# A change to a kernel

A Trainium2 kernel in raw Bass for eight cores. Each change is traced through the code before it is run; then its result is given, and at the end why.

## The inputs

From the reference program:

~~~python
D_MODEL = 1024
BATCH = 1
SEQ = 2048
DEPTH = 1
CHUNK = 64
HEAD_DIM = 64
ROPE_THETA = 10000.0
EPS = 1e-6
NEG_INF = -1e30
SWA_Q_HEADS = 8
SWA_KV_HEADS = 2
SWA_GROUP = SWA_Q_HEADS // SWA_KV_HEADS
SWA_WINDOW = 128
SWA_WINDOW_CHUNKS = SWA_WINDOW // CHUNK
SWA_Q_W = SWA_Q_HEADS * HEAD_DIM
SWA_KV_W = SWA_KV_HEADS * HEAD_DIM
SGU_GROUPS = 4
SGU_GROUP_WIDTH = 64
SGU_WIDTH = SGU_GROUPS * SGU_GROUP_WIDTH
SGU_BLOCK = 128
MEM_LEN = 256
MEM_HEADS = 4
MEM_WIDTH = MEM_HEADS * HEAD_DIM
N_BRANCHES = 3
D_FF = 4 * D_MODEL
IN_COLS = SWA_Q_W + 2 * SWA_KV_W + 2 * SGU_WIDTH + MEM_WIDTH
MIX_WIDTH = SWA_Q_W + SGU_WIDTH + MEM_WIDTH
IN_SPLITS = (SWA_Q_W, SWA_Q_W + SWA_KV_W, SWA_Q_W + 2 * SWA_KV_W,
             SWA_Q_W + 2 * SWA_KV_W + 2 * SGU_WIDTH)
kernel_name = 'hybrid_chunk_causal_gated_block'
_drawn_inputs = setup_inputs
def setup_inputs(seed: int = 0) -> dict:
    key = jax.random.key(seed)
    ks = jax.random.split(key, 24)
    f32 = jnp.float32
    nrm = lambda k, shp, scale: jax.random.normal(k, shp, f32) * scale
    gain = lambda k, shp: 1.0 + 0.02 * jax.random.normal(k, shp, f32)
    x = jax.random.normal(ks[0], (BATCH, SEQ, D_MODEL), f32)
    mem = jax.random.normal(ks[1], (BATCH, MEM_LEN, D_MODEL), f32)
    offset = jax.random.randint(ks[2], (BATCH,), 0, 65536, dtype=jnp.int32)
    positions = (offset[:, None] + jnp.arange(SEQ, dtype=jnp.int32)[None, :]).astype(jnp.int32)
    w_branch = jnp.concatenate([
        nrm(ks[13], (DEPTH, SWA_Q_W, D_MODEL), SWA_Q_W ** -0.5),
        nrm(ks[14], (DEPTH, SGU_WIDTH, D_MODEL), SGU_WIDTH ** -0.5),
        nrm(ks[15], (DEPTH, MEM_WIDTH, D_MODEL), MEM_WIDTH ** -0.5)], axis=1)
    return {
        'x': x,
        'mem': mem,
        'positions': positions,
        'attn_norm_g': gain(ks[3], (DEPTH, D_MODEL)),
        'w_in': nrm(ks[4], (DEPTH, D_MODEL, IN_COLS), D_MODEL ** -0.5),
        'swa_sinks': nrm(ks[5], (DEPTH, SWA_Q_HEADS), 1.0),
        'sgu_ln_g': gain(ks[6], (DEPTH, SGU_WIDTH)),
        'sgu_ln_b': nrm(ks[7], (DEPTH, SGU_WIDTH), 0.02),
        'sgu_w_s': nrm(ks[8], (DEPTH, SGU_GROUPS, SGU_BLOCK, SGU_BLOCK), SGU_BLOCK ** -0.5),
        'sgu_b_s': 1.0 + nrm(ks[9], (DEPTH, SGU_GROUPS, SGU_BLOCK), 0.1),
        'mem_norm_g': gain(ks[10], (DEPTH, D_MODEL)),
        'w_mem_kv': nrm(ks[11], (DEPTH, D_MODEL, 2 * MEM_WIDTH), D_MODEL ** -0.5),
        'w_gate': nrm(ks[12], (DEPTH, D_MODEL, N_BRANCHES * D_MODEL), D_MODEL ** -0.5),
        'b_gate': nrm(ks[16], (DEPTH, N_BRANCHES * D_MODEL), 0.02),
        'w_branch': w_branch,
        'w_out': nrm(ks[17], (DEPTH, D_MODEL, D_MODEL), D_MODEL ** -0.5),
        'ffn_norm_g': gain(ks[18], (DEPTH, D_MODEL)),
        'w_ff1': nrm(ks[19], (DEPTH, D_MODEL, D_FF), D_MODEL ** -0.5),
        'w_ff2': nrm(ks[20], (DEPTH, D_FF, D_MODEL), D_FF ** -0.5),
        'final_norm_g': gain(ks[21], (D_MODEL,)),
    }
def setup_inputs(seed=0):
    import zlib
    import numpy as np
    out = dict(_drawn_inputs(seed))
    spreads = {}
    factors = {'attn_norm_g': 4.737,
     'swa_sinks': 64.0,
     'sgu_ln_g': 22.508,
     'sgu_ln_b': 21.743,
     'mem_norm_g': 8.0,
     'b_gate': 8.0,
     'ffn_norm_g': 12.668,
     'final_norm_g': 7.593,
     'sgu_b_s': 3.725}
    for name, (base, spread) in spreads.items():
        noise = np.random.default_rng([zlib.crc32(name.encode()), seed]).standard_normal(out[name].shape)
        drawn = base * np.exp(spread * noise) if base else spread * noise
        out[name] = __import__('jax').numpy.asarray(drawn.astype(out[name].dtype))
    for name, factor in factors.items():
        out[name] = (out[name] * factor).astype(out[name].dtype)
    return out
~~~

## The kernel

This version passes the check below. Parts that the changes do not touch are left out, as marked.

~~~python
import concourse.bass as bass
from concourse import mybir
from contextlib import ExitStack
F32 = mybir.dt.float32
F32R = mybir.dt.float32r
I32 = mybir.dt.int32
ACT = mybir.ActivationFunctionType
ALU = mybir.AluOpType
AX = mybir.AxisListType
CORES = 8
P = 128
D = 1024
KC = D // P
SEQ = 2048
T = SEQ // CORES
CH = 64
HALO = CH
TH = HALO + T
# ... lines 19 to 26 left out
WINDOWS = (0, HALO, TH - P)
FIRST, TOGETHER = 4, 4
BLOCK = TH + TOGETHER * P
ATTEND = 0
Q_S, V_S, U_S, Z_S, QM_S = 4, 5, 6, 8, 10
PROJ, MEM_STRIPS, GATES, BRANCH, OUT, QUARTERS = 12, 4, 24, 8, 8, 4
# ... lines 33 to 35 left out
OUT0 = BRANCH0 + BRANCH
FF0 = OUT0 + OUT
STRIPS = FF0 + QUARTERS * 2 * KC
# ... lines 39 to 43 left out
C_BGATE = 32
C_SINK = 56
C_INVF, C_SIGN, C_HALFPI, C_MASK = 60, 61, 62, 63
GAINS = 64
C_BS = GAINS
C_LNG = C_BS + 2 * P
C_LNB = C_LNG + 256
C_WS = C_LNB + 256
C_ALL = C_WS + 4 * P
ST_MAX, ST_NEGM, ST_SINKEXP, ST_SUM, ST_RDEN = 0, 4, 8, 12, 16
ST_BN, ST_LN, ST_LNRSTD = 20, 32, 36
ST_MS, ST_RSTD, ST_MEM_MS, ST_MEM_RSTD, ST_Y_MS, ST_Y_RSTD = 40, 44, 48, 50, 52, 54
ST_X1_SUM, ST_R2, ST_Y_SUM = 56, 58, 60
ST_QSCALE = 48 + 16
TWO_PI_PARTS = (6.28125, 0.00193023681640625, 5.062669515609741e-06, 7.6936233e-09)
ROUND = 12582912.0
def build(nc, xw, memT, early, weights, small, gfin, yT):
    ctx = ExitStack()
    with ctx:
        def sb(name, shape, dt=F32):
            return ctx.enter_context(nc.sbuf_tensor(name, shape, dt))
        def sem(name):
            return ctx.enter_context(nc.semaphore(name))
        H = sb("H", [P, 2 * KC * TH], F32R)
# ... lines 68 to 74 stand in the diff
        XW = sb("XW", [P, GAINS + KC * BLOCK])
        mem_x = sb("mem_x", [P, KC * MEM])
        G = sb("G", [P, GATES * T])
        C = sb("C", [P, C_ALL - GAINS])
        HB = sb("HB", [P, GATES])
        EARLY = sb("EARLY", [P, TH + P], I32)
        POS, ident = EARLY[:, 0:TH], EARLY[:, TH:TH + P].bitcast(F32)
        ang, turns, COS, SIN = (sb(n, [P, TH]) for n in ("ang", "turns", "COS", "SIN"))
        x_rows, x_rstd_bc = sb("x_rows", [P, 3 * P]), sb("x_rstd_bc", [P, TH])
        mem_rows, mem_rstd_bc = sb("mem_rows", [P, MEM]), sb("mem_rstd_bc", [P, MEM])
        k_raw, k_rot, v_raw = sb("k_raw", [P, TH]), sb("k_rot", [P, TH]), sb("v_raw", [P, TH])
        z_raw, z_y, z_g = sb("z_raw", [P, 4 * T]), sb("z_y", [P, 4 * T]), sb("z_g", [P, 4 * T])
        qm = sb("qm", [P, 2 * T])
        KM, VM = sb("KM", [P, 2 * MEM]), sb("VM", [P, MT * 256])
        v_tok = sb("v_tok", [P, NCH * P])
        probsT, ff_rows = sb("probsT", [P, 1024]), sb("ff_rows", [P, 4 * T])
        st = sb("st", [P, 66])
        neg_sink = sb("neg_sink", [P, 4])
        mh, one = sb("mh", [P, 1]), sb("one", [P, 1])
        PS = ctx.enter_context(nc.psum_tensor("PS", [P, 8 * 512], F32))
        def bank(i, n=512, o=0):
            return PS[:, 512 * i + o:512 * i + o + n]
        blocks = XW[:, GAINS:GAINS + KC * BLOCK].rearrange("p (k c) -> p k c", c=BLOCK)
        col = lambda c, n=1: XW[:, c:c + n] if c < GAINS else C[:, c - GAINS:c - GAINS + n]
        f32 = lambda ap: ap.bitcast(F32)
        x_at = lambda k, t0=0: XW[:, GAINS + k * BLOCK + t0:GAINS + k * BLOCK + TH]
# ... lines 101 to 104 left out
        x_sq, mem_sq = G[:, 0:KC * TH], G[:, KC * TH:KC * TH + KC * MEM]
        term = [z_raw[:, 0:3 * T], z_y[:, 0:3 * T]]
        ln_v, mixed = q_rot[:, 0:NT, :], q_rot[:, 2:4, :]
        x1 = G[:, 0:KC * T]
        x2 = G[:, KC * T:2 * KC * T].rearrange("p (t c) -> p t c", t=NT)
        x1_tok = G[:, 2 * KC * T:3 * KC * T].rearrange("p (t c) -> p t c", t=NT)
        gain_row = mem_x[:, 0:D]
        probs = [mem_x[:, j * 1024:(j + 1) * 1024] for j in range(2)]
        low_side = [q_rot[:, j, :] for j in range(2)]
        summed = [q_raw[:, j, :] for j in range(2)]
        hid = [q_raw[:, 2 + j, :] for j in range(2)]
        warm = z_y[:, 0:T]
        scores = PS[:, 1024:2048].rearrange("p (c k) -> p c k", k=256)
        raw_loaded = [sem(f"raw_loaded{j}") for j in range(RAW_SLOTS)]
        first_loaded = [sem(f"first_loaded{k}") for k in range(KC)]
        mem_loaded = [sem(f"mem_loaded{j}") for j in range(2)]
        y_stored = [sem(f"y_stored{j}") for j in range(4)]
        gain_loaded = sem("gain_loaded")
        early_loaded, rest_loaded = (sem(n) for n in ("early_loaded", "rest_loaded"))
        names = """half_hi half_lo w_hi w_lo strip_done act_evicted dve_evicted setup hb_ready power_set warm_set
            x_hi h_ready x_squared x_sum x_stat x_ms x_rstd x_rows_ready x_spread x_rstd_ready
            mem_hi mem_ready mem_squared mem_sum mem_stat mem_ms mem_rstd mem_rows_ready mem_spread mem_rstd_ready
            angle_step angle trig rope_scaled q_scaled k_swapped k_step k_ready q_swapped q_step q_ready
            v_turned v_copied z_step z_y_ready z_tanh z_ready
# ... lines 129 to 135 stand in the diff
        def place(h):
            return 2 * (h % 2) + h // 2
        def acc(half, t):
            return bank(4 + 2 * half + t)
        ff1_strip = lambda q, j: FF0 + q * 2 * KC + j
        ff2_strip = lambda q, m: FF0 + q * 2 * KC + KC + m
        hidden = lambda q: (M_hi, M_lo) if q % 2 == 0 else (O_hi, O_lo)
        def dve_evictions(s):
            return s - V_S + 1 - (MEM0 - QM_S if s >= MEM0 else 0)
        y_part = lambda j: x2[:, j // 2, 512 * (j % 2):512 * (j % 2 + 1)]
        program = ctx.enter_context(nc.Block())
        @program.sync
        def _(sp):
            def load(s):
                if s >= FIRST + RAW_SLOTS:
                    sp.wait_ge(sig["w_lo"], s - RAW_SLOTS - FIRST + 1)
                sp.dma_start(RAW[s % RAW_SLOTS][:], weights[s - FIRST, :, :]).then_inc(raw_loaded[s % RAW_SLOTS], 16)
            half = KC * MEM // 2
            for k in range(KC):
                part = slice(GAINS + k * BLOCK if k else 0, GAINS + (k + 1) * BLOCK)
                sp.dma_start(XW[:, part], xw[:, part]).then_inc(first_loaded[k], 16)
            load(4)
            load(5)
            sp.dma_start(EARLY[:], early[:, :]).then_inc(early_loaded, 16)
            for s in range(6, 10):
                load(s)
            for j in range(2):
                part = slice(j * half, (j + 1) * half)
                sp.dma_start(mem_x[:, part], memT[:, part]).then_inc(mem_loaded[j], 16)
                load(10 + j)
            for s in range(12, FF0 + 4):
# ... lines 167 to 171 left out
            for s in range(FF0 + 4, STRIPS):
# ... lines 173 to 179 left out
        def _(pe):
            def product(s, k, out, hi, lo, start, stop, shared=False):
                w = slice(k * P, (k + 1) * P)
                wh, wl = W_hi[s % W_SLOTS][:, w], W_lo[s % W_SLOTS][:, w]
                pe.matmul(out, wh, hi, start=start, stop=False, skip_group_check=shared)
                pe.matmul(out, wh, lo, start=False, stop=False, skip_group_check=shared)
                return pe.matmul(out, wl, hi, start=False, stop=stop, skip_group_check=shared)
            def strip(s, out, src, pitch, first, width):
                pe.wait_ge(sig["w_lo"], s - HALVED + 1)
                for k in range(KC):
                    t = slice(k * pitch + first, k * pitch + first + width)
                    last = product(s, k, out, src[0][:, t], src[1][:, t], k == 0, k == KC - 1)
                last.then_inc(sig["strip_done"], 1)
# ... lines 193 to 201 left out
            def by_token(s, half, out, src, pitch, first, ready=None):
                pe.wait_ge(sig["w_lo"], s - HALVED + 1)
                for i in range(KC // 2):
                    k = half * KC // 2 + i
                    if ready:
                        pe.wait_ge(ready, k + 1)
                    w = slice(256 * i, 256 * (i + 1))
                    wh, wl = W_hi[s % W_SLOTS][:, w], W_lo[s % W_SLOTS][:, w]
                    for t in range(2):
                        tokens = slice(k * pitch + first + t * P, k * pitch + first + (t + 1) * P)
                        hi, lo = src[0][:, tokens], src[1][:, tokens]
# ... lines 213 to 216 left out
                last.then_inc(sig["strip_done"], 1)
# ... lines 218 to 223 left out
            def token_stat(src, out, starts, name):
                for j, t in enumerate(starts):
                    last = pe.matmul(out[:, j:j + 1], src[:, t:t + P], one[:], start=True, stop=True)
                last.then_inc(name, 1)
            H_both, M_both = (H_hi, H_lo), (M_hi, M_lo)
            def first_strips():
                for k in range(KC):
# ... lines 231 to 233 left out
                    for i in range(TOGETHER):
                        w = slice((k % 2 * TOGETHER + i) * P, (k % 2 * TOGETHER + i + 1) * P)
                        t = slice(k * TH + (HALO if i else 0), (k + 1) * TH)
# ... lines 237 to 240 left out
                    if k % 2:
                        last.then_inc(sig["strip_done"], 1)
            def proj(s):
                if s >= V_S:
                    bank_free(s)
                at, width = (0, TH) if s == V_S else (HALO, T)
                strip(s, bank(4 if s == Q_S else s % 2, width), H_both, TH, at, width)
# ... lines 248 to 266 left out
            for j in range(2):
                by_token(Z_S + j, j, bank(4), H_both, TH, HALO)
# ... lines 269 to 274 left out
            for j in range(2):
                by_token(MEM0 + j, j, bank(5), M_both, MEM, 0, sig["mem_ready"])
# ... lines 277 to 279 left out
            for s in range(MEM0 + 2, GATE0):
                bank_free(s)
                strip(s, bank(s % 2, MEM), M_both, MEM, 0, MEM)
            def swa_scores(n):
# ... lines 284 to 287 left out
                for c in (0, 2, 1, 3):
                    kv, pair = c // 2, c % 2
                    rows = slice(CH * kv, CH * kv + CH)
# ... lines 291 to 317 left out
            def mem_scores(t):
# ... lines 319 to 321 left out
                for h in range(4):
                    rows = slice(CH * (h % 2), CH * (h % 2) + CH)
# ... lines 324 to 342 left out
            for g in range(GATES):
# ... lines 344 to 353 left out
                for t in range(NT):
                    if g == 12 + ATTEND + 4 * t:
                        mem_scores(t)
                    if g == 15 + ATTEND + 4 * t:
                        mem_turn(t)
                    if g == 17 + ATTEND + 4 * t:
                        mem_pv(t)
                s = GATE0 + g
                bank_free(s)
                strip(s, bank(s % 2, T), H_both, TH, HALO, T)
            pe.wait_ge(sig["p_ready"], (NCH + NT))
            pe.wait_ge(sig["probsT_copied"], NCH + NT)
            for m in range(BRANCH):
                s, at = BRANCH0 + m, 1024 + 1024 * (m % 2)
                if m >= 2:
                    pe.wait_ge(sig["term_ready"], m - 1)
                pe.wait_ge(sig["w_lo"], s - HALVED + 1)
                for j, (k0, k1) in enumerate(((0, 4), (4, 6), (6, 8))):
                    if m == 0:
                        if j == 1:
                            pe.wait_ge(sig["sgu_ready"], 1)
                        else:
                            pe.wait_ge(sig["o_ready"], NCH if j == 0 else NCH + NT)
                    for k in range(k0, k1):
# ... lines 378 to 392 stand in the diff
                            pe.wait_ge(sig["w_lo"], s + j - HALVED + 1)
# ... lines 394 to 412 stand in the diff
                for j in range(KC):
# ... lines 414 to 426 stand in the diff
                for half in range(2):
                    for t in range(NT):
                        for j in range(4):
                            at = (4 * half + j) * T + t * P
                            last = turn(acc(half, t)[:, j * P:(j + 1) * P], x1[:, at:at + P])
                        last.then_inc(sig["x1_turned"], 1)
            def ff2(q):
                hi, lo = hidden(q)
                if q == 0:
                    pe.wait_ge(sig["x1_copied"], 4)
                def part(m, t):
                    s, half, pair = ff2_strip(q, m), m // 4, m % 4
                    wh, wl = W_hi[s % W_SLOTS], W_lo[s % W_SLOTS]
                    pe.wait_ge(sig["w_lo"], s - HALVED + 1)
                    for i in range(2):
                        k = 2 * pair + i
                        if half == 0 and t == 0:
                            pe.wait_ge(sig["hid_ready"], q * KC + k + 1)
                        tokens, cols = slice(k * T + t * P, k * T + (t + 1) * P), slice(512 * i, 512 * (i + 1))
                        begin, end = q == 0 and k == 0, q == QUARTERS - 1 and k == KC - 1
                        pe.matmul(acc(half, t), hi[:, tokens], wh[:, cols], start=begin, stop=False)
                        pe.matmul(acc(half, t), hi[:, tokens], wl[:, cols], start=False, stop=False)
                        last = pe.matmul(acc(half, t), lo[:, tokens], wh[:, cols], start=False, stop=end)
                    if t == 0 and q == QUARTERS - 1 and pair == 3:
                        last.then_inc(sig["first_done"], 1)
                    if t == 1:
                        last.then_inc(sig["strip_done"], 1)
# ... lines 454 to 464 left out
        def _(act):
            def split_hi(s):
# ... lines 467 to 469 left out
                act.wait_ge(sig["strip_done"], s - W_SLOTS + 1)
                act.activation(W_hi[s % W_SLOTS][:], RAW[s % RAW_SLOTS][:], ACT.Copy).then_inc(sig["w_hi"], 1)
            def mean_square(src, c, n, name):
                act.activation(st[:, c:c + n], src, ACT.Copy, scale=1.0 / D, bias=EPS).then_inc(name, 1)
            def mem_hi(k):
                t = slice(k * MEM, (k + 1) * MEM)
                if k % 4 == 0:
                    act.wait_ge(mem_loaded[k // 4], 16)
                act.activation(M_hi[:, t], mem_x[:, t], ACT.Copy, scale=col(C_GMEM + k)).then_inc(sig["mem_hi"], 1)
            def x_hi(k):
                t = slice(k * TH, (k + 1) * TH)
                act.wait_ge(first_loaded[k], 16)
                act.activation(H_hi[:, t], x_at(k), ACT.Copy, scale=col(C_GATTN + k)).then_inc(sig["x_hi"], 1)
            def half_hi(k):
                j, part = k // 2, slice(k % 2 * TOGETHER * P, (k % 2 + 1) * TOGETHER * P)
                act.activation(W_hi[j][:, part], first_w(k), ACT.Copy).then_inc(sig["half_hi"], 1)
            def evict(i):
                s = FIRST - 1 if i < TOGETHER else Q_S + i - TOGETHER
                act.wait_ge(sig["strip_done"], s + 1)
                dst = q_raw[:, i - 1, :] if i else k_raw[:]
                act.activation(dst, bank(i, T if i else TH), ACT.Copy).then_inc(sig["act_evicted"], 1)
            def evict_qm(j):
                act.wait_ge(sig["strip_done"], QM_S + j + 1)
                act.activation(qm[:, j * T:(j + 1) * T], bank((QM_S + j) % 2, T), ACT.Copy).then_inc(sig["act_evicted"], 1)
            def x_square(k):
                act.activation(x_sq[:, k * TH:(k + 1) * TH], x_at(k), ACT.Square).then_inc(sig["x_squared"], 1)
            def mem_squares(j):
                t = slice(2 * j * MEM, 2 * (j + 1) * MEM)
# ... lines 498 to 513 left out
            act.activation(HB[:], col(C_BGATE, GATES), ACT.Copy, scale=0.5).then_inc(sig["hb_ready"], 1)
# ... lines 515 to 519 left out
            act.activation(x_rstd_bc[:], bank(2, TH), ACT.Copy).then_inc(sig["x_rstd_ready"], 1)
# ... lines 521 to 532 left out
            act.activation(v_tok[:], bank(5), ACT.Copy).then_inc(sig["v_copied"], 1)
# ... lines 534 to 537 left out
            act.activation(SIN[:], ang[:], ACT.Sin, scale=col(C_SIGN)).then_inc(sig["trig"], 1)
            act.activation(turns[:], ang[:], ACT.Abs).then_inc(sig["trig"], 1)
            act.wait_ge(sig["trig"], 2)
            act.activation(COS[:], turns[:], ACT.Sin, bias=col(C_HALFPI), scale=-1.0).then_inc(sig["trig"], 1)
# ... lines 542 to 551 left out
            act.activation(mem_rstd_bc[:], bank(3, MEM), ACT.Copy).then_inc(sig["mem_rstd_ready"], 1)
# ... lines 553 to 555 left out
            def gelu_tanh():
                act.wait_ge(sig["z_y_ready"], 1)
                act.activation(z_y[:], z_y[:], ACT.Tanh, scale=GELU_S).then_inc(sig["z_tanh"], 1)
            def gate_slot(g):
                split_hi(GATE0 + g + W_SLOTS)
                act.wait_ge(sig["dve_evicted"], dve_evictions(GATE0 + g))
                act.activation(G3[:, g, :], gate_in[g % 2], ACT.Tanh, bias=HB[:, g:g + 1], scale=0.5)\
                    .then_inc(sig["gate_ready"], 1)
            def swa_exps(n):
                act.wait_ge(sig["neg_max"], n + 1)
                for c in range(4):
                    act.activation(probs[n % 2][:, c * P:(c + 1) * P], scores[:, c, 0:P], ACT.Exp, scale=SCALE,
# ... lines 568 to 572 left out
            def mem_exps(t):
                act.wait_ge(sig["neg_max"], NCH + t + 1)
                for c in range(4):
                    act.activation(probs[t % 2][:, c * MEM:(c + 1) * MEM], scores[:, c, :], ACT.Exp,
                                   scale=st[:, ST_QSCALE + t:ST_QSCALE + t + 1],
                                   bias=st[:, ST_NEGM + c:ST_NEGM + c + 1],
                                   accum_out=st[:, ST_SUM + c:ST_SUM + c + 1]).then_inc(sig["exp_done"], 1)
            def turned_copy(i, width):
                act.wait_ge(sig["turned"], i + 1)
                act.activation(probsT[:, 0:width], PS[:, 2048:2048 + width], ACT.Copy).then_inc(sig["probsT_copied"], 1)
            def head_major(tile, k0, n, t0, width):
                return tile[:].rearrange("p (k t) -> p k t", t=T)[:, k0:k0 + n, t0:t0 + width]
            def swa_o(n):
                act.wait_ge(sig["pv_done"], n + 1)
                act.activation(head_major(O_hi, 0, 4, n * CH, CH), bank(7, 256).rearrange("p (s c) -> p s c", c=CH),
                               ACT.Copy).then_inc(sig["o_hi"], 1)
            def mem_o(t):
                act.wait_ge(sig["pv_done"], NCH + t + 1)
                act.activation(head_major(O_hi, 6, 2, t * P, P), bank(7, 256).rearrange("p (s c) -> p s c", c=P),
                               ACT.Copy).then_inc(sig["o_hi"], 1)
            def sgu_o():
                act.wait_ge(sig["sgu_o"], 1)
                act.activation(O_hi[:, 4 * T:6 * T].rearrange("p (j t) -> p j t", t=T), mixed, ACT.Copy).then_inc(sig["sgu_hi"], 1)
            def square_x2(half):
                for t in range(NT):
                    i, c = 2 * half + t, ST_Y_SUM + 2 * t + half
                    act.wait_ge(sig["x2_ready"], i + 1)
                    if half == 0:
                        act.wait_ge(sig["x1_sum"], NT)
                    else:
                        act.wait_ge(sig["x2_sum"], i - 1)
                    act.activation(ff_rows[:, 512 * t:512 * (t + 1)], x2[:, t, 512 * half:512 * (half + 1)], ACT.Square,
                                   scale=1.0 / 32, accum_out=st[:, c:c + 1]).then_inc(sig["x2_sum"], 1)
            for g in range(GATES):
                if g == ATTEND:
                    swa_exps(0)
                gate_slot(g)
                for n in range(NCH):
                    if g == 3 * n + 2 + ATTEND:
                        turned_copy(n, 512)
                        swa_exps(n + 1) if n + 1 < NCH else mem_exps(0)
                    if g == 3 * n + 4 + ATTEND:
                        swa_o(n)
                if g == 3 + ATTEND:
                    gelu_tanh()
                if g == 14 + ATTEND:
                    sgu_o()
                for t in range(NT):
                    if g == 14 + ATTEND + 4 * t:
                        turned_copy(NCH + t, 1024)
                    if g == 15 + ATTEND + 4 * t and t + 1 < NT:
                        mem_exps(t + 1)
                    if g == 16 + ATTEND + 4 * t:
                        mem_o(t)
            for m in range(BRANCH):
                split_hi(BRANCH0 + m + W_SLOTS)
                if m < BRANCH - 1:
# ... lines 630 to 639 stand in the diff
            def ff1(q):
                hi = hidden(q)[0]
                for j in range(KC):
                    i = q * KC + j
                    act.wait_ge(sig["strip_done"], ff1_strip(q, j) + 1)
                    if i >= 2:
                        act.wait_ge(sig["ff1_evicted"], i - 1)
                    act.activation(low_side[i % 2], bank((i + 2) % 3, T, T), ACT.Copy).then_inc(sig["low_side"], 1)
                    split_hi(ff1_strip(q, j) + W_SLOTS)
                    act.wait_ge(sig["hid_sq"], i + 1)
                    act.activation(hi[:, j * T:(j + 1) * T], hid[i % 2], ACT.Copy).then_inc(sig["hid_hi"], 1)
                    if i in (4, 5):
                        for t in range(NT):
                            half = i - 4
                            act.wait_ge(sig["x1_turned"], 2 * half + t + 1)
                            act.activation(x1_tok[:, t, 512 * half:512 * (half + 1)], acc(half, t), ACT.Copy)\
                                .then_inc(sig["x1_copied"], 1)
                    if i in (6, 7):
                        t = i - 6
                        act.wait_ge(sig["x1_copied"], 4)
                        if t == 1:
                            act.wait_ge(sig["x1_sum"], 1)
                        act.activation(ff_rows[:], x1_tok[:, t, :], ACT.Square,
                                       accum_out=st[:, ST_X1_SUM + t:ST_X1_SUM + t + 1]).then_inc(sig["x1_sum"], 1)
# ... lines 664 to 672 left out
            act.activation(y_part(2), y_part(2), ACT.Copy, scale=st[:, ST_Y_RSTD + 1:ST_Y_RSTD + 2]).then_inc(sig["y_scaled"], 1)
# ... lines 674 to 676 left out
        def _(dve):
            def split_lo(s):
# ... lines 679 to 682 left out
                dve.tensor_tensor(lo[:], raw, f32(hi[:]), ALU.subtract).then_inc(sig["w_lo"], 1)
            def rows_of(dst, c, n, ready, name):
                dve.wait_ge(ready, 1)
                dve.tensor_copy(dst[:, 0:n * P].rearrange("p (t c) -> p t c", c=P),
                                st[:, c:c + n].unsqueeze(2).to_broadcast([P, n, P])).then_inc(name, 1)
            def mem_low(k):
                t = slice(k * MEM, (k + 1) * MEM)
                dve.wait_ge(sig["mem_hi"], k + 1)
                dve.scalar_tensor_tensor(M_lo[:, t], mem_x[:, t], col(C_GMEM + k), f32(M_hi[:, t]), ALU.mult, ALU.subtract)\
                    .then_inc(sig["mem_ready"], 1)
            def x_low(k):
                t = slice(k * TH, (k + 1) * TH)
                dve.wait_ge(sig["x_hi"], k + 1)
                dve.scalar_tensor_tensor(H_lo[:, t], x_at(k), col(C_GATTN + k), f32(H_hi[:, t]), ALU.mult, ALU.subtract)\
                    .then_inc(sig["h_ready"], 1)
            def half_lo(k):
                j, part = k // 2, slice(k % 2 * TOGETHER * P, (k % 2 + 1) * TOGETHER * P)
                dve.wait_ge(sig["half_hi"], k + 1)
                dve.tensor_tensor(W_lo[j][:, part], first_w(k), f32(W_hi[j][:, part]), ALU.subtract)\
                    .then_inc(sig["half_lo"], 1)
            def x_fold(i):
# ... lines 704 to 706 left out
                other = slice(TH, 2 * TH) if i == 3 else slice(2 * (i + 1) * TH, 2 * (i + 2) * TH)
                if i:
                    dve.wait_ge(sig["x_sum"], i)
                dve.tensor_tensor(x_sq[:, 0:n], x_sq[:, 0:n], x_sq[:, other], ALU.add).then_inc(sig["x_sum"], 1)
            def mem_fold(i):
# ... lines 712 to 715 left out
                dve.tensor_tensor(mem_sq[:, 0:n], mem_sq[:, 0:n], mem_sq[:, n:2 * n], ALU.add).then_inc(sig["mem_sum"], 1)
# ... lines 717 to 726 left out
            dve.tensor_scalar(neg_sink[:], col(C_SINK, 4), -1.0, None, ALU.mult).then_inc(sig["setup"], 1)
            def evict(s, dst, src, scale):
                dve.wait_ge(sig["strip_done"], s + 1)
                dve.tensor_tensor(dst, src, scale, ALU.mult).then_inc(sig["dve_evicted"], 1)
            own = x_rstd_bc[:, HALO:TH]
            chunked = lambda ap: ap.rearrange("p s (n c) -> p s n c", c=CH)
            over = lambda ap: ap[:, HALO:TH].unsqueeze(1).to_broadcast([P, 4, T])
            def angles(part):
                if part == 0:
                    dve.wait_ge(early_loaded, 16)
                    dve.tensor_scalar(ang[:], POS, col(C_INVF), None, ALU.mult).then_inc(sig["angle_step"], 1)
                    dve.wait_ge(sig["angle_step"], 1)
                    dve.tensor_scalar(turns[:], ang[:], 1.0 / 6.283185307179586, ROUND, ALU.mult, ALU.add)\
                        .then_inc(sig["angle_step"], 1)
                    dve.wait_ge(sig["angle_step"], 2)
                    dve.tensor_scalar(turns[:], turns[:], -ROUND, None, ALU.add).then_inc(sig["angle_step"], 1)
                for j in (2 * part, 2 * part + 1):
                    dve.wait_ge(sig["angle_step"], 3 + j)
                    dve.scalar_tensor_tensor(ang[:], turns[:], -TWO_PI_PARTS[j], ang[:], ALU.mult, ALU.add)\
# ... lines 746 to 749 left out
            def scale_angles():
                dve.wait_ge(sig["trig"], 3)
                dve.tensor_tensor(SIN[:], SIN[:], x_rstd_bc[:], ALU.mult).then_inc(sig["rope_scaled"], 1)
                dve.tensor_tensor(COS[:], COS[:], x_rstd_bc[:], ALU.mult).then_inc(sig["rope_scaled"], 1)
            def turn_keys():
                dve.wait_ge(sig["k_swapped"], 4 * 16)
                dve.wait_ge(sig["rope_scaled"], 2)
                dve.tensor_tensor(k_rot[:], k_rot[:], SIN[:], ALU.mult).then_inc(sig["k_step"], 1)
                dve.tensor_tensor(k_raw[:], k_raw[:], COS[:], ALU.mult).then_inc(sig["k_step"], 1)
                dve.wait_ge(sig["k_step"], 2)
                dve.tensor_tensor(k_rot[:], k_rot[:], k_raw[:], ALU.add).then_inc(sig["k_ready"], 1)
            def turn_queries(step):
                if step == 0:
                    dve.wait_ge(sig["q_swapped"], 4 * 16)
                    dve.wait_ge(sig["rope_scaled"], 2)
                    dve.tensor_tensor(q_rot, q_rot, over(SIN), ALU.mult).then_inc(sig["q_step"], 1)
                elif step == 1:
                    dve.tensor_tensor(q_raw, q_raw, over(COS), ALU.mult).then_inc(sig["q_step"], 1)
                else:
                    dve.wait_ge(sig["q_step"], 2)
                    dve.tensor_tensor(q_rope.rearrange("p n (s c) -> p s n c", c=CH), chunked(q_rot), chunked(q_raw), ALU.add).then_inc(sig["q_ready"], 1)
            def gelu_argument():
                dve.wait_ge(sig["dve_evicted"], QM_S - V_S)
                dve.scalar_tensor_tensor(z_y[:], z_raw[:], GELU_C, z_raw[:], ALU.mult, ALU.mult).then_inc(sig["z_step"], 1)
            def gelu_argument_rest():
                dve.wait_ge(sig["z_step"], 1)
                dve.scalar_tensor_tensor(z_y[:], z_y[:], 1.0, z_raw[:], ALU.add, ALU.mult).then_inc(sig["z_y_ready"], 1)
            def gelu_twice():
                dve.wait_ge(sig["z_tanh"], 1)
                dve.scalar_tensor_tensor(z_g[:], z_y[:], 1.0, z_raw[:], ALU.add, ALU.mult).then_inc(sig["z_ready"], 1)
# ... lines 780 to 785 left out
            def evict_tokens(s, dst, src, c):
                dve.wait_ge(sig["strip_done"], s + 2)
                for t in range(2):
                    cols = slice(256 * t, 256 * (t + 1))
                    dve.tensor_scalar(dst[:, cols], src[:, cols], st[:, c + t:c + t + 1], None, ALU.mult)\
                        .then_inc(sig["dve_evicted"], 1)
            for s in range(U_S, MEM0):
# ... lines 793 to 796 left out
                elif s == QM_S:
                    dve.tensor_scalar(st[:, ST_QSCALE:ST_QSCALE + NT], st[:, ST_RSTD + 1:ST_RSTD + 1 + NT], SCALE, None,
                                      ALU.mult).then_inc(sig["q_scaled"], 1)
# ... lines 800 to 815 left out
            for j in range(MEM_STRIPS):
                if j == 0:
                    dve.wait_ge(sig["strip_done"], MEM0 + 1)
# ... lines 819 to 834 left out
            def swa_head(n):
                dve.wait_ge(sig["scored"], n + 1)
                sc3 = scores[:, :, 0:P]
                if n == 0:
                    dve.tensor_scalar(sc3[:, :, 0:CH], sc3[:, :, 0:CH], col(C_MASK), None, ALU.add).then_inc(sig["masked"], 1)
# ... lines 840 to 843 left out
                dve.scalar_tensor_tensor(st[:, ST_NEGM:ST_NEGM + 4], st[:, ST_MAX:ST_MAX + 4], -SCALE, neg_sink[:],
                                         ALU.mult, ALU.min).then_inc(sig["neg_max"], 1)
                dve.wait_ge(sig["neg_max"], n + 1)
                dve.tensor_tensor(st[:, ST_SINKEXP:ST_SINKEXP + 4], st[:, ST_NEGM:ST_NEGM + 4], col(C_SINK, 4), ALU.add)\
                    .then_inc(sig["shifted"], 1)
            def mem_head(t):
# ... lines 850 to 854 left out
                dve.tensor_scalar(st[:, ST_NEGM:ST_NEGM + 4], st[:, ST_MAX:ST_MAX + 4], st[:, ST_QSCALE + t:ST_QSCALE + t + 1],
                                  -1.0, ALU.mult, ALU.mult).then_inc(sig["neg_max"], 1)
            def normalise(i, width):
# ... lines 858 to 860 left out
                dve.tensor_tensor(p3, p3, st[:, ST_RDEN:ST_RDEN + 4].unsqueeze(2).to_broadcast([P, 4, width]), ALU.mult)\
                    .then_inc(sig["p_ready"], 1)
            def swa_tail(n):
                dve.wait_ge(sig["exp_done"], 5 * (n + 1))
                dve.tensor_tensor(st[:, ST_SUM:ST_SUM + 4], st[:, ST_SUM:ST_SUM + 4],
                                  st[:, ST_SINKEXP:ST_SINKEXP + 4], ALU.add).then_inc(sig["den_done"], 1)
# ... lines 867 to 871 left out
            def low(k0, n, t0, width, i):
                view = lambda tile: tile[:].rearrange("p (k t) -> p k t", t=T)[:, k0:k0 + n, t0:t0 + width]
                dve.wait_ge(sig["o_hi"], i + 1)
                dve.tensor_tensor(view(O_lo), bank(7, 256).rearrange("p (s c) -> p s c", c=width), f32(view(O_hi)),
                                  ALU.subtract).then_inc(sig["o_ready"], 1)
            def layer_norm():
                dve.wait_ge(sig["z_ready"], 1)
                for t in range(NT):
                    bn, mv = slice(ST_BN + 6 * t, ST_BN + 6 * t + 6), slice(ST_LN + 2 * t, ST_LN + 2 * t + 2)
# ... lines 881 to 883 left out
            def layer_norm_rest():
                dve.wait_ge(sig["ln_rstd"], NT)
                dve.wait_ge(sig["ln_var"], NT)
                for t in range(NT):
                    v = ln_v[:, t, :]
                    dve.tensor_scalar(v, z_g[:, 256 * (NT + t):256 * (NT + t + 1)], st[:, ST_LN + 2 * t:ST_LN + 2 * t + 1],
                                      st[:, ST_LNRSTD + t:ST_LNRSTD + t + 1], ALU.subtract, ALU.mult).then_inc(sig["ln_x"], 1)
                    dve.wait_ge(sig["ln_x"], t + 1)
                    dve.tensor_tensor(v, v, col(C_LNG, 256), ALU.mult).then_inc(sig["ln_gx"], 1)
                    dve.wait_ge(sig["ln_gx"], t + 1)
                    dve.tensor_tensor(v, v, col(C_LNB, 256), ALU.add).then_inc(sig["ln_ready"], 1)
            def sgu_out():
# ... lines 896 to 898 left out
                dve.tensor_tensor(mixed.rearrange("p j (t c) -> p j t c", c=P), tiled(bank(6)), bias, ALU.add)\
                    .then_inc(sig["sgu_bias"], 1)
                dve.wait_ge(sig["sgu_bias"], 1)
                dve.scalar_tensor_tensor(mixed, mixed, 0.5, z_g[:, 0:2 * T].rearrange("p (j t) -> p j t", t=T), ALU.mult, ALU.mult)\
                    .then_inc(sig["sgu_o"], 1)
            def sgu_low():
# ... lines 905 to 907 left out
                dve.tensor_tensor(own(O_lo), mixed, f32(own(O_hi)), ALU.subtract)\
# ... lines 909 to 930 left out
                if g == 10 + ATTEND:
                    layer_norm_rest()
                if g == 14 + ATTEND:
                    sgu_out()
                if g == 15 + ATTEND:
                    sgu_low()
                for t in range(NT):
                    if g == 13 + ATTEND + 4 * t:
                        mem_tail(t)
                    if g == 15 + ATTEND + 4 * t and t + 1 < NT:
                        mem_head(t + 1)
                    if g == 16 + ATTEND + 4 * t:
                        low(6, 2, t * P, P, NCH + t)
                split_lo(GATE0 + g + LO_AHEAD)
            three = lambda ap: ap.rearrange("p (j t) -> p j t", t=T)
            def terms(m):
                at = 1024 + 1024 * (m % 2)
                dve.wait_ge(sig["strip_done"], BRANCH0 + m + 1)
                if m == 0:
                    dve.wait_ge(sig["gate_ready"], GATES)
                if m >= 2:
                    dve.wait_ge(sig["merged_ready"], m - 1)
                gates = G[:].rearrange("p (j m t) -> p j m t", m=BRANCH, t=T)[:, :, m, :]
# ... lines 954 to 962 stand in the diff
                dve.wait_ge(sig["term_ready"], m + 1)
                dve.tensor_tensor(t3[:, 0:T], t3[:, 0:T], t3[:, T:2 * T], ALU.add).then_inc(sig["last_sum"], 1)
                dve.wait_ge(sig["last_sum"], 1)
                dve.tensor_tensor(t3[:, 0:T], t3[:, 0:T], t3[:, 2 * T:3 * T], ALU.add).then_inc(sig["last_sum"], 1)
            terms(0)
            split_lo(BRANCH0 + LO_AHEAD)
            for m in range(1, BRANCH - 1):
                terms(m)
                merged_low(m - 1)
                split_lo(BRANCH0 + m + LO_AHEAD)
            terms(BRANCH - 1)
            last_sums(BRANCH - 1)
            merged_low(BRANCH - 2)
            merged_low(BRANCH - 1)
# ... lines 977 to 984 stand in the diff
                dve.wait_ge(sig["hf_hi"], m + 1)
                dve.scalar_tensor_tensor(F[:, m, 1, :], x1[:, t], col(C_GFFN + m), f32(F[:, m, 0, :]), ALU.mult, ALU.subtract)\
                    .then_inc(sig["hf_ready"], 1)
                if m == OUT - 1:
                    split_lo(OUT0 + m + LO_AHEAD)
            def ff1(q):
                hi, lo = hidden(q)
                for j in range(KC):
                    i, t = q * KC + j, slice(j * T, (j + 1) * T)
                    dve.wait_ge(sig["low_side"], i + 1)
                    dve.tensor_tensor(summed[i % 2], bank((i + 2) % 3, T), low_side[i % 2], ALU.add).then_inc(sig["ff1_evicted"], 1)
                    dve.wait_ge(sig["ff1_evicted"], i + 1)
                    dve.scalar_tensor_tensor(hid[i % 2], summed[i % 2], 0.0, summed[i % 2], ALU.max, ALU.mult)\
                        .then_inc(sig["hid_sq"], 1)
                    split_lo(ff1_strip(q, j) + LO_AHEAD)
                    dve.wait_ge(sig["hid_sq"], i + 1)
                    dve.wait_ge(sig["hid_hi"], i + 1)
                    dve.tensor_tensor(lo[:, t], hid[i % 2], f32(hi[:, t]), ALU.subtract).then_inc(sig["hid_ready"], 1)
            def x2_of(half, t):
                cols = slice(512 * half, 512 * (half + 1))
                if t == 0:
                    dve.wait_ge(sig["first_done"], half + 1)
                else:
                    dve.wait_ge(sig["strip_done"], ff2_strip(QUARTERS - 1, 4 * half + 3) + 1)
                dve.scalar_tensor_tensor(x2[:, t, cols], acc(half, t), st[:, ST_R2 + t:ST_R2 + t + 1], x1_tok[:, t, cols],
                                         ALU.mult, ALU.add).then_inc(sig["x2_ready"], 1)
            for q in range(QUARTERS):
                ff1(q)
                if q == 0:
                    dve.wait_ge(sig["x1_sum"], NT)
                    dve.tensor_scalar(st[:, ST_R2:ST_R2 + NT], st[:, ST_X1_SUM:ST_X1_SUM + NT], 1.0 / D, EPS, ALU.mult, ALU.add)\
                        .then_inc(sig["x1_ms"], 1)
                    dve.wait_ge(sig["x1_ms"], 1)
                    dve.reciprocal(st[:, ST_R2:ST_R2 + NT], st[:, ST_R2:ST_R2 + NT]).then_inc(sig["r2_ready"], 1)
                for m in range(KC):
                    split_lo(ff2_strip(q, m) + LO_AHEAD)
                    if q == QUARTERS - 1 and m == 4:
                        dve.wait_ge(sig["r2_ready"], 1)
# ... lines 1023 to 1025 left out
            def mean_of(t):
# ... lines 1027 to 1029 left out
                dve.tensor_tensor(st[:, c:c + 1], st[:, c:c + 1], sums[:, t, 1:2], ALU.add).then_inc(sig["x2_sums"], 1)
            def y_of(j):
                c = ST_Y_RSTD + j // 2
                dve.wait_ge(sig["y_rstd"], j // 2 + 1)
                dve.scalar_tensor_tensor(y_part(j), y_part(j), st[:, c:c + 1], gain_row[:, 512 * (j % 2):512 * (j % 2 + 1)],
                                         ALU.mult, ALU.mult).then_inc(sig["y_ready"], 1)
            dve.wait_ge(sig["x2_sum"], NT)
            dve.tensor_scalar(st[:, ST_Y_MS:ST_Y_MS + NT], sums[:, :, 0], EPS, None, ALU.add).then_inc(sig["x2_ms"], 1)
            dve.wait_ge(gain_loaded, 16)
            dve.tensor_tensor(y_part(2), y_part(2), gain_row[:, 0:512], ALU.mult).then_inc(sig["x2g_ready"], 1)
# ... lines 1040 to 1047 left out
        def _(pool):
# ... lines 1049 to 1054 left out
            def swap_halves(dst, src, name):
                for j in range(4):
                    o = 32 * (j ^ 1)
                    pool.dma_start(dst[32 * j:32 * j + 32], src[o:o + 32]).then_inc(name, 16)
# ... lines 1059 to 1066 left out
            for t in range(NT):
                c, v = ST_LNRSTD + t, ST_LN + 2 * t + 1
                pool.wait_ge(sig["ln_var"], t + 1)
                pool.tensor_scalar(st[:, c:c + 1], st[:, v:v + 1], 4.0 * EPS, None, ALU.add).then_inc(sig["ln_step"], 1)
                pool.wait_ge(sig["ln_step"], t + 1)
                power(st[:, c:c + 1], st[:, c:c + 1], 1, sig["ln_rstd"])
            for m in range(BRANCH - 1):
                t3 = term[m % 2]
                pool.wait_ge(sig["term_ready"], m + 1)
                pool.tensor_tensor(t3[:, 0:T], t3[:, 0:T], t3[:, T:2 * T], ALU.add).then_inc(sig["merged_sum"], 1)
                pool.wait_ge(sig["merged_sum"], 2 * m + 1)
                pool.tensor_tensor(t3[:, 0:T], t3[:, 0:T], t3[:, 2 * T:3 * T], ALU.add).then_inc(sig["merged_sum"], 1)
# ... lines 1079 to 1081 left out
def layout(x, mem, positions, attn_norm_g, w_in, swa_sinks, sgu_ln_g, sgu_ln_b, sgu_w_s, sgu_b_s, mem_norm_g,
# ... lines 1083 to 1113 left out
    padded = np.concatenate([np.zeros((HALO, D), x.dtype), x[0]])
    positions = np.concatenate([np.zeros((1, HALO), positions.dtype), positions], axis=1)
    unit = np.eye(P, dtype=np.float32).view(np.int32)
    maps = []
    for c in range(CORES):
# ... lines 1119 to 1128 left out
        here = slice(c * T, c * T + TH)
# ... lines 1130 to 1147 left out
~~~

## The check

Each version is built for the chip and then run in the instruction-level simulator with its race detector on. The run must end, and the outputs must be finite and agree with the reference within bounds. A version can fail by a data race, a semaphore race, a deadlock, NaN or inf, wrong values, a read of memory that it has not written, or a refusal by the build. The simulator fills memory that was never written with NaN and refuses most reads of bytes that still belong to an earlier tile. The race detector takes semaphore waits and drains, with what follows from them, as order. Queue order serves between TensorE's matmuls and transposes, except in the row-tile case below; on another engine it does not order a compute instruction's write after an earlier compute instruction's read, whatever the distance. It also counts as data races, when nothing orders them, two engines on one PSUM bank and 32-partition quadrant, reads included; two matmuls from different row tiles of one tiling mode into one bank and quadrant; and two Pool instructions in which different Q7 cores both read or both write the same 16 partitions, the cores being counted from each operand's start partition. A wait on an engine's compute instruction covers its earlier compute instructions. Most reads of SBUF or PSUM bytes last written under another tensor's name are refused, padding included.

## Change 1, to the kernel above

~~~diff
--- before.py
+++ after.py
@@ -68,7 +68,9 @@
         H_hi, H_lo = (H[:, v * KC * TH:(v + 1) * KC * TH] for v in range(2))
         F = H[:, 0:2 * KC * T].rearrange("p (k v t) -> p k v t", v=2, t=T)
         O_hi, O_lo = sb("O_hi", [P, KC * T], F32R), sb("O_lo", [P, KC * T], F32R)
-        M_hi, M_lo = sb("M_hi", [P, KC * T], F32R), sb("M_lo", [P, KC * T], F32R)
+        M = sb("M", [P, 2 * KC * T], F32R)
+        M_hi, M_lo = (M[:, v * KC * T:(v + 1) * KC * T] for v in range(2))
+        merged = M[:].rearrange("p (k v t) -> p k v t", v=2, t=T)
         RAW = [sb(f"RAW{j}", [P, D]) for j in range(RAW_SLOTS)]
         W_hi = [sb(f"W_hi{j}", [P, D], F32R) for j in range(W_SLOTS)]
         W_lo = [sb(f"W_lo{j}", [P, D], F32R) for j in range(W_SLOTS)]
@@ -129,7 +131,7 @@
             ln_stat ln_var ln_step ln_rstd ln_x ln_gx ln_ready sgu_mixed sgu_bias sgu_o sgu_hi sgu_ready
             scored masked row_max neg_max shifted exp_done den_done rden_done p_ready turned probsT_copied pv_done o_hi o_ready
             gate_ready term_ready merged_sum last_sum merged_hi merged_ready
-            x1_ready hf_hi hf_ready x1_turned x1_copied x1_sum x1_ms r2_ready
+            out_low out_summed x1_ready hf_hi hf_ready x1_turned x1_copied x1_sum x1_ms r2_ready
             low_side ff1_evicted hid_hi hid_sq hid_ready first_done x2_ready x2_sum x2_sums x2g_ready y_scaled
             x2_ms y_rstd y_ready""".split()
         sig = {n: sem(n) for n in names}
@@ -378,15 +380,12 @@
                         t = slice(k * T, (k + 1) * T)
                         last = product(s, k, PS[:, at + j * T:at + (j + 1) * T], O_hi[:, t], O_lo[:, t], k == k0, k == k1 - 1)
                 last.then_inc(sig["strip_done"], 1)
-            def in_three(s, k, out, src, start, stop):
-                t = slice(k * T, (k + 1) * T)
-                return product(s, k, out, src[0][:, t], src[1][:, t], start, stop)
             def side_by_side(s, k, out, src, start, stop):
                 w = slice(k * P, (k + 1) * P)
                 wh, wl = W_hi[s % W_SLOTS][:, w], W_lo[s % W_SLOTS][:, w]
                 pe.matmul(out, wh, src[:, k, :, :].rearrange("p v t -> p (v t)"), start=start, stop=False)
                 return pe.matmul(out[:, 0:T], wl, src[:, k, 0, :], start=False, stop=stop)
-            def strip_pair(s, outs, src, ready, late, contract):
+            def strip_pair(s, outs, src, ready, late):
                 for first, end in ((0, KC - late), (KC - late, KC)):
                     for j in range(2):
                         if first == 0:
@@ -394,19 +393,19 @@
                         for k in range(first, end):
                             if j == 0:
                                 pe.wait_ge(ready, k + 1)
-                            last = contract(s + j, k, outs[j], src, k == 0, k == KC - 1)
+                            last = side_by_side(s + j, k, outs[j], src, k == 0, k == KC - 1)
                         if end == KC:
                             last.then_inc(sig["strip_done"], 1)
-            def ff1_strip_product(s, out):
+            def strip_by_side(s, out, src):
                 pe.wait_ge(sig["w_lo"], s - HALVED + 1)
                 for k in range(KC):
-                    last = side_by_side(s, k, out, F, k == 0, k == KC - 1)
+                    last = side_by_side(s, k, out, src, k == 0, k == KC - 1)
                 last.then_inc(sig["strip_done"], 1)
             pe.wait_ge(sig["dve_evicted"], dve_evictions(GATE0 + GATES - 1))
-            strip_pair(OUT0, (bank(0, T), bank(1, T)), M_both, sig["merged_ready"], 2, in_three)
+            strip_pair(OUT0, (bank(0), bank(1)), merged, sig["merged_ready"], 2)
             for m in range(2, OUT):
                 pe.wait_ge(sig["x1_ready"], m - 1)
-                strip(OUT0 + m, bank(m % 2, T), M_both, T, 0, T)
+                strip_by_side(OUT0 + m, bank(m % 2), merged)
             def ff1_bank(i):
                 return bank((i + 2) % 3)
             def ff1(q):
@@ -414,13 +413,13 @@
                     i = q * KC + j
                     if i == 0:
                         pe.wait_ge(sig["x1_ready"], OUT - 1)
-                        strip_pair(FF0, (ff1_bank(0), ff1_bank(1)), F, sig["hf_ready"], 1, side_by_side)
+                        strip_pair(FF0, (ff1_bank(0), ff1_bank(1)), F, sig["hf_ready"], 1)
                     elif i >= 2:
                         if i == 2:
                             pe.wait_ge(sig["x1_ready"], OUT)
                         else:
                             pe.wait_ge(sig["ff1_evicted"], i - 2)
-                        ff1_strip_product(ff1_strip(q, j), ff1_bank(i))
+                        strip_by_side(ff1_strip(q, j), ff1_bank(i), F)
                     if i == 3:
                         turn_x1()
             def turn_x1():
@@ -630,10 +629,14 @@
                     act.wait_ge(sig["merged_sum"], 2 * m + 2)
                 else:
                     act.wait_ge(sig["last_sum"], 2)
-                act.activation(M_hi[:, m * T:(m + 1) * T], term[m % 2][:, 0:T], ACT.Copy, scale=0.5)\
+                act.activation(merged[:, m, 0, :], term[m % 2][:, 0:T], ACT.Copy, scale=0.5)\
                     .then_inc(sig["merged_hi"], 1)
             for m in range(OUT):
                 t = slice(m * T, (m + 1) * T)
+                act.wait_ge(sig["strip_done"], OUT0 + m + 1)
+                if m >= 2:
+                    act.wait_ge(sig["out_summed"], m - 1)
+                act.activation(low_side[m % 2], bank(m % 2, T, T), ACT.Copy).then_inc(sig["out_low"], 1)
                 act.wait_ge(sig["x1_ready"], m + 1)
                 act.activation(F[:, m, 0, :], x1[:, t], ACT.Copy, scale=col(C_GFFN + m)).then_inc(sig["hf_hi"], 1)
                 split_hi(OUT0 + m + W_SLOTS)
@@ -954,9 +957,8 @@
                 dve.scalar_tensor_tensor(three(term[m % 2]), gates, 1.0, three(PS[:, at:at + 3 * T]), ALU.add, ALU.mult)\
                     .then_inc(sig["term_ready"], 1)
             def merged_low(m):
-                t = slice(m * T, (m + 1) * T)
                 dve.wait_ge(sig["merged_hi"], m + 1)
-                dve.scalar_tensor_tensor(M_lo[:, t], term[m % 2][:, 0:T], 0.5, f32(M_hi[:, t]), ALU.mult, ALU.subtract)\
+                dve.scalar_tensor_tensor(merged[:, m, 1, :], term[m % 2][:, 0:T], 0.5, f32(merged[:, m, 0, :]), ALU.mult, ALU.subtract)\
                     .then_inc(sig["merged_ready"], 1)
             def last_sums(m):
                 t3 = term[m % 2]
@@ -977,8 +979,10 @@
             split_lo(BRANCH0 + BRANCH - 1 + LO_AHEAD)
             for m in range(OUT):
                 t = slice(m * T, (m + 1) * T)
-                dve.wait_ge(sig["strip_done"], OUT0 + m + 1)
-                dve.tensor_tensor(x1[:, t], bank(m % 2, T), x_at(m, HALO), ALU.add).then_inc(sig["x1_ready"], 1)
+                dve.wait_ge(sig["out_low"], m + 1)
+                dve.tensor_tensor(x1[:, t], bank(m % 2, T), low_side[m % 2], ALU.add).then_inc(sig["out_summed"], 1)
+                dve.wait_ge(sig["out_summed"], m + 1)
+                dve.tensor_tensor(x1[:, t], x1[:, t], x_at(m, HALO), ALU.add).then_inc(sig["x1_ready"], 1)
                 dve.wait_ge(sig["x1_ready"], m + 1)
                 if m < OUT - 1:
                     split_lo(OUT0 + m + LO_AHEAD)
~~~

### Trace

1. Hunks in order.
   - Tensors: `M_hi` and `M_lo` become column halves of one F32R tensor `M` [P, 4096]. `merged` views the same bytes as (k, v, t), so chunk k has hi at 512k and lo at 512k+256.
   - Names: semaphores `out_low` and `out_summed` are added.
   - PE: `in_three` goes and `strip_pair` always uses `side_by_side`. `ff1_strip_product` becomes `strip_by_side(s, out, src)`. OUT strips write full `bank(0)` and `bank(1)` from `merged`; FF1 strips pass `F`.
   - ACT: merged hi goes to `merged[:, m, 0, :]`. The OUT loop gains a strip_done wait, an out_summed wait and a copy of `bank(m % 2, T, T)` to `low_side[m % 2]`.
   - DVE: merged low goes to `merged[:, m, 1, :]`. x1 is now formed by two adds, with waits on out_low and out_summed.

2. Shapes and space. KC\*T = 8\*256 = 2048, so two tensors of 2048 columns become one of 4096; the bytes are equal. `M_hi[:, t]` with t up to 2048 still slices, since MEM is 256 for the memory rows. `H_hi`, `H_lo` and `F` are already built this way on `H`. `src[:, k, :, :].rearrange("p v t -> p (v t)")` is 512 contiguous F32R columns, at the moving limit of 512, and the output is 512 fp32 columns, one bank. Legal.

3. Does `merged` overwrite memory rows still in use? Chunk m=0 hi covers M columns 0..255 (old M_hi chunk 0). Chunk m=4 hi covers 2048..2303, old M_lo chunk 0, which DVE wrote and ACT now writes. The old contents were read by PE in strips MEM0 to GATE0-1. DVE's own read of M_hi in `mem_low` precedes `mem_ready`, for which PE waits. ACT writes merged hi after `split_hi(BRANCH0 + m + W_SLOTS)`, which waits strip_done for BRANCH0+m; PE completes matmuls in order, so all memory strips are done. DVE writes merged low after merged_hi. Closed.

4. Who writes `merged` before PE reads it? For k=0, PE waits `ready` (merged_ready) at 1 before `side_by_side` reads both v. That increment follows DVE's write of v=1, which followed `merged_hi` >= 1. For k=6 and 7, in the late part, PE waits 7 and 8 with j=0; j=1 runs afterwards. OUT m=2..7 come after all eight waits. Closed.

5. Does ff1(0) overwrite `merged` while OUT strips read it? `hidden(0)` is (M_hi, M_lo). ACT writes hi[:, 0:256] only after `strip_done` >= ff1_strip(0,0)+1, past every OUT strip in PE order. DVE writes lo after `hid_hi`. Merged chunks 0 to 3 lie in M_hi, 4 to 7 in M_lo; both are covered by the same wait.

6. Arithmetic of a strip. At k=0 the first matmul has start=True over 512 columns, giving wh·hi in 0..255 and wh·lo in 256..511. The second adds wl·hi to 0..255 with start=False. No second start falls inside the bank, so the Trainium skill's warning about `first_mm` clearing a whole bank's bits does not bite. At k=7 the strip ends with `stop=True` on the left half. ACT takes the right half, DVE adds the left, then `x_at(m, HALO)` is added. The total is the same three products plus x.

7. Bank 0 and 1 reuse. Before OUT0 PE waits dve_evicted for the last gate, and the first matmul also waits merged_ready, which follows `terms(0)`, hence gate_ready at GATES. BRANCH products use columns 1024.. and 2048.., banks 2 to 5.
   - m=2 writes bank 0 after x1_ready >= 1: x1_ready 1 follows out_summed 1 (DVE read of bank 0), which follows out_low 1 (ACT read).
   - m=5 writes bank 1 after x1_ready >= 4, m=3 done.
   - m=7 writes bank 1 after x1_ready >= 6, m=5 done.
   - FF1 i=0 uses bank 2; i=1 uses bank 0 after x1_ready >= 7 (m=6 done); i=2 uses bank 1 after x1_ready >= 8.
   
   Is ACT ever on the same bank as DVE? DVE reads bank(m % 2) only after out_low m+1. ACT's next copy from that bank is m+2, whose strip_done itself needs x1_ready m+1. During the pair, ACT reads bank 0 while PE finishes bank 1, a different bank. Closed.

8. `low_side[j]` is q_rot[:, j, :]. Its earlier tenant `ln_v` was written by DVE and is consumed before `sgu_out`; the PE wait for it lies in left-out lines, yet `sgu_out` writes the result that leads to `sgu_ready`, for which PE waits at branch m=0. ACT's first copy needs strip_done OUT0+1, later still. `mixed` is q_rot[:, 2:4], disjoint.
   - m=0, 1: no previous copy. m=2: out_summed >= 1, the read of m=0 done. m=7: out_summed >= 6, m=5 done.
   - ff1 i=0 and 1 copy without an ff1_evicted wait. Could DVE still be reading m=6 or m=7? ACT has passed `act.wait_ge(sig["x1_ready"], m + 1)` at m=7, value 8, after both reads. Closed by that line.

9. x1 in G. The first add at m=0 writes G columns 0..255, once a gate read by DVE in `terms`. A write after a read on DVE needs more than queue order: terms → term_ready → pool or last_sums → merged_hi → merged_ready → PE → strip_done → ACT → out_low, which DVE waits on. All eight terms are covered, since strip OUT0 needs merged_ready 8. The second add waits out_summed m+1 before reading x1 in place. ACT reads x1 only after x1_ready, now given by the second add. Closed.

10. Semaphores. out_low: only ACT increments, to 8. out_summed: only DVE, to 8. x1_ready and merged_ready keep one increment per m. No wait can be met by another engine's increment.

11. Can the new loop lock? ACT at m: strip_done OUT0+m+1, out_summed m-1, copy, x1_ready m+1, hf_hi, split_hi. DVE at m: out_low m+1, adds, split_lo(OUT0+m+LO_AHEAD), hf_hi m+1. For m=0: PE finishes OUT0, ACT copies, DVE adds, ACT gives hf_hi 1. For m=2: PE waits x1_ready 1, ACT has out_summed 1. New edge: DVE at m now needs ACT past split_hi(OUT0+m-1+W_SLOTS). DVE has by then done split_lo(OUT0+m-1+LO_AHEAD). The raw slot for that split_hi needs split_lo of a strip RAW_SLOTS earlier; the constants are left out. In ff1, low_side i+2 likewise follows split_hi(s_i+W_SLOTS), and DVE has then done split_lo(s_i+LO_AHEAD); the distances are identical, so the same constants satisfy both. At m=7, DVE delays its split until after its hf step, but x1 of m=7 needs only ACT past m=6's split, for which split_lo at m=6 came early. After m=7 the FF1 copy of i=0 follows split_hi(OUT0+7+W_SLOTS), and DVE does split_lo(OUT0+7+LO_AHEAD) after hf_hi 8 without any later wait on ACT's copy. Closed.

12. Left-over names: `M_both` still serves the memory strips, `strip` still serves projections, gates and memory; `in_three` has no printed caller left. The strip_done wait in DVE was removed, but out_low implies it.

13. Weighing: no fault found. The riskiest new access is ACT's copy into `low_side[m % 2]` from the shared bank, closed by out_summed m-1 for the buffer and by PE's x1_ready m-1 for the bank. The residual doubt lies in the left-out slot constants and split waits. The forecast is a pass.

Verdict before the run: it passes the check (chance of passing: 91 in 100).

### Result

The version passed the check.

## Why change 1 passed

A near version failed with a data race:

~~~text
PsumBankConflict: PSUM bank conflict (core 0): Activation READ(PS) and the earlier DVE READ(PS) both use PSUM bank 0, partitions 0-31, and nothing orders them: the earlier instruction is DVE instruction #206 and engine Activation is only synchronized with DVE instructions through #204.
Prior Instruction I-4178 : DVE TensorTensor wait:S[strip_done]>=49 out=[dt.float32@G_set:[[6144, 128], [1, 256]]] in=[dt.float32@PS_set:[[4096, 128], [1, 256]], dt.float32@XW_set+128:[[6720, 128], [1, 256]]] op=AluOpType.add  update:S[x1_high]++1
[cut]
~~~

From that version to this one:

~~~diff
--- before.py
+++ after.py
@@ -132,5 +132,5 @@
             scored masked row_max neg_max shifted exp_done den_done rden_done p_ready turned probsT_copied pv_done o_hi o_ready
             gate_ready term_ready merged_sum last_sum merged_hi merged_ready
-            out_low x1_high x1_ready hf_hi hf_ready x1_turned x1_copied x1_sum x1_ms r2_ready
+            out_low out_summed x1_ready hf_hi hf_ready x1_turned x1_copied x1_sum x1_ms r2_ready
             low_side ff1_evicted hid_hi hid_sq hid_ready first_done x2_ready x2_sum x2_sums x2g_ready y_scaled
             x2_ms y_rstd y_ready""".split()
@@ -636,5 +636,5 @@
                 act.wait_ge(sig["strip_done"], OUT0 + m + 1)
                 if m >= 2:
-                    act.wait_ge(sig["x1_ready"], m - 1)
+                    act.wait_ge(sig["out_summed"], m - 1)
                 act.activation(low_side[m % 2], bank(m % 2, T, T), ACT.Copy).then_inc(sig["out_low"], 1)
                 act.wait_ge(sig["x1_ready"], m + 1)
@@ -980,9 +980,8 @@
             for m in range(OUT):
                 t = slice(m * T, (m + 1) * T)
-                dve.wait_ge(sig["strip_done"], OUT0 + m + 1)
-                dve.tensor_tensor(x1[:, t], bank(m % 2, T), x_at(m, HALO), ALU.add).then_inc(sig["x1_high"], 1)
-                dve.wait_ge(sig["x1_high"], m + 1)
                 dve.wait_ge(sig["out_low"], m + 1)
-                dve.tensor_tensor(x1[:, t], x1[:, t], low_side[m % 2], ALU.add).then_inc(sig["x1_ready"], 1)
+                dve.tensor_tensor(x1[:, t], bank(m % 2, T), low_side[m % 2], ALU.add).then_inc(sig["out_summed"], 1)
+                dve.wait_ge(sig["out_summed"], m + 1)
+                dve.tensor_tensor(x1[:, t], x1[:, t], x_at(m, HALO), ALU.add).then_inc(sig["x1_ready"], 1)
                 dve.wait_ge(sig["x1_ready"], m + 1)
                 if m < OUT - 1:
~~~

The easiest place to break is one PSUM bank with two readers. `side_by_side` now fills a whole bank, ACT copies `bank(m % 2, T, T)` and DVE adds `bank(m % 2, T)`. The halves are disjoint, but the bank and its quadrants are the same. The message counts two unordered reads of one bank as a conflict, and the Trainium skill's PSUM page does too, for disjoint columns as well.

`dve.wait_ge(sig["out_low"], m + 1)` now stands before the DVE read, so that read follows ACT's copy. In the other direction, ACT's copy of strip m+2 waits for `strip_done`. PE produces it only after `pe.wait_ge(sig["x1_ready"], m - 1)` at its own m, which follows the earlier DVE read.

In the near version DVE read the bank after `strip_done` alone, the signal that also released ACT's copy, and waited for `out_low` only before the second add. The message shows that read: `wait:S[strip_done]>=49`, `x1_high`, bank 0, with ACT synchronized only through DVE #204 and the read being #206. The G and PS operands carry no offset, so it is m = 0. The ACT side is not named; it is likely the m = 0 copy, since the m = 2 copy waited for `x1_ready` 1.

`low_side` reuse is held by `out_summed` at m - 1, and at the start of ff1 by ACT's `x1_ready` wait at 8.

On a chip. No chip run of this version is shown, and a pass in the simulator leaves that open.

The trace in hindsight. The forecast was right. Step 7 decided it: it asks whether ACT and DVE can be on one bank and answers with "DVE reads bank(m % 2) only after out_low m+1", the order that the near version lacked. Step 13 names the same copy as the riskiest access, though it cites the reuse waits and not `out_low`.

Step 11 rested on the left-out W_SLOTS, RAW_SLOTS and LO_AHEAD, and step 8 partly on left-out waits around `ln_v`. The pass settles both doubts for the simulator: the run ended, and no race on `q_rot` was reported.

To carry over. When a matmul output is widened to a whole PSUM bank and its halves go to ACT and DVE, check that one engine's read waits for the other's, because disjoint columns and a shared `strip_done` wait do not separate them.
